# A change to a kernel

A Trainium2 kernel in Tile for eight cores. Each change is traced through the code before it is run; then its result is given, and at the end why.

## The inputs

From the reference program:

~~~python
D_MODEL = 1024
BATCH = 1
SEQ = 1024
DEPTH = 1
N_META = 16
GRID_W = 64
M_HEADS = 4
M_DV = 256
M_DK = 128
M_INNER = M_HEADS * M_DV
M_CONV = 3
M_CHUNK = 64
NA_HEADS = 8
NA_DH = 64
NA_INNER = NA_HEADS * NA_DH
NA_WIN_H_MAX = 8
NA_WIN_W = 16
NA_SEG_W = NA_WIN_W
NA_REGION_W = 2 * NA_WIN_W
N_BRANCH = 2
D_FF = 4 * D_MODEL
EPS = 1e-6
NEG_LOG_GATE = -1e9
OFF_MX = 0
OFF_MO = OFF_MX + M_INNER
OFF_MG = OFF_MO + M_INNER
OFF_Q = OFF_MG + 4 * M_HEADS
OFF_K = OFF_Q + NA_INNER
OFF_V = OFF_K + NA_INNER
OFF_G = OFF_V + NA_INNER
D_IN_PROJ = OFF_G + N_BRANCH * D_MODEL
kernel_name = "hybrid_mlstm_natten_block"
_first_inputs = setup_float32
_narrow_inputs = setup_float32
~~~

The reference program's inputs, by name, type and shape, before any split over the cores:

~~~text
x: bfloat16 [1, 1024, 1024]
meta_tokens: bfloat16 [16, 1024]
norm1_g: bfloat16 [1024]
w_in: bfloat16 [1024, 5648]
mlstm_conv_w: bfloat16 [3, 1, 1024]
mlstm_conv_b: bfloat16 [1024]
mlstm_wq: bfloat16 [4, 256, 128]
mlstm_wk: bfloat16 [4, 256, 128]
mlstm_gate_b: bfloat16 [4, 4]
mlstm_norm_g: bfloat16 [4, 256]
mlstm_skip: bfloat16 [1024]
na_q_norm_g: bfloat16 [64]
na_k_norm_g: bfloat16 [64]
na_rpb: bfloat16 [8, 15, 31]
na_meta_bias: bfloat16 [8, 16]
w_branch_a: bfloat16 [1024, 1024]
w_branch_b: bfloat16 [512, 1024]
w_out: bfloat16 [1024, 1024]
norm2_g: bfloat16 [1024]
w_ff1: bfloat16 [1024, 4096]
w_ff2: bfloat16 [4096, 1024]
~~~

## The kernel

This version passes the check below. Parts that the changes do not touch are left out, as marked.

~~~python
import numpy as np
import ml_dtypes
import concourse.bass as bass
import concourse.tile as tile
from concourse import mybir
from contextlib import ExitStack
BF = mybir.dt.bfloat16
F32 = mybir.dt.float32
ACT = mybir.ActivationFunctionType
ALU = mybir.AluOpType
AX = mybir.AxisListType
NEG = -1.0e30
RG = [list(range(8))]
OFF_O, OFF_G4, OFF_Q, OFF_K, OFF_V, OFF_G = 1024, 2048, 2064, 2576, 3088, 3600
# ... lines 15 to 46 left out
def kernel(tc: tile.TileContext, ins: dict, outs: list) -> None:
    nc = tc.nc
    pid = nc.partition_id()
    hh = pid // 2
    jj = pid % 2
    jd = pid // 4
    x = ins["x"][0]
    w_in = ins["w_in"].rearrange("(k p) n -> p k n", p=128)
    out = outs[0][0]
    ctab = nc.inline_tensor(_consts(), name="ctab")
    cbt = nc.inline_tensor(_consts_bf(), name="cbt")
    tz = nc.dram_tensor("rpb_pad", [15, 128], BF)
    with ExitStack() as es:
        P0 = es.enter_context(tc.sbuf_pool(name="P", bufs=1))
        WP = es.enter_context(tc.sbuf_pool(name="WP", bufs=11))
# ... lines 62 to 64 left out
        ps2 = es.enter_context(tc.psum_pool(name="ps2", bufs=1))
        P = fe.enter_context(tc.sbuf_pool(name="PF", bufs=1))
        T1 = fe.enter_context(tc.sbuf_pool(name="T1", bufs=1))
        T2 = fe.enter_context(tc.sbuf_pool(name="T2", bufs=2))
        def bank(dt=F32):
            return ps1.tile([128, 2048 // (4 if dt == F32 else 2)], dt, name="bk", tag="bk")
        def gbank():
            return psg.tile([128, 512], F32, name="gk", tag="gk")
        eps6 = P0.tile([128, 1], F32, name="eps6")
        nc.gpsimd.memset(eps6[:], 1e-6)
# ... lines 75 to 81 stand in the diff
        xr2 = [big((128, 4, 1024)) for _ in range(2)]
        xt = []
        def load_x(t):
# ... lines 85 to 93 stand in the diff
        nc.scalar.dma_start(out=xsm[17:18, :], in_=x[bass.ds(512 - jj, 1), :])
        load_x(1)
        w_tm = P.tile([128, 8, 196], BF, name="w_tm")
# ... lines 97 to 114 stand in the diff
        nc.sync.dma_start(out=wq[:], in_=ins["mlstm_wq"].rearrange("h (c p) d -> p (h c) d", p=128))
        nc.sync.dma_start(out=wk[:], in_=ins["mlstm_wk"].rearrange("h (c p) d -> p (h c) d", p=128))
        B2 = P.tile([128, 14, 64], BF, name="B2")
        tzap = tz[:, :]
        for half in range(2):
            src = bass.AP(tensor=tzap.tensor, offset=tzap.offset + (1 - half) * 128, ap=[[1, 64], [128, 14], [1, 64]])
            nc.sync.dma_start(out=B2[half * 64:(half + 1) * 64, :, :], in_=src)
        vrow = P.tile([22, 128], BF, name="vrow")
        nc.gpsimd.dma_start(out=vrow[8:14, :], in_=ins["mlstm_conv_w"].rearrange("w o (c p) -> (w o c) p", p=128))
        nc.gpsimd.dma_start(out=vrow[14:16, :], in_=ins["mlstm_conv_b"].rearrange("(c p) -> c p", p=128))
        for r, nm in ((20, "na_q_norm_g"), (21, "na_k_norm_g")):
            for e in range(2):
                nc.gpsimd.dma_start(out=vrow[r:r + 1, e * 64:(e + 1) * 64], in_=ins[nm].rearrange("(o d) -> o d", o=1))
        nc.gpsimd.dma_start(out=vrow[0:8, :], in_=ins["norm2_g"].rearrange("(k p) -> k p", p=128))
        nc.gpsimd.dma_start(out=vrow[16:18, :], in_=ins["mlstm_skip"].rearrange("(c p) -> c p", p=128))
        nc.gpsimd.dma_start(out=vrow[18:20, :], in_=ins["mlstm_norm_g"].rearrange("h (c p) -> (h c) p", p=128))
        gbB = P.tile([128, 4], BF, name="gbB")
        with nc.allow_non_contiguous_dma(reason="gate bias to every partition"):
            nc.gpsimd.dma_start(out=gbB[:], in_=ins["mlstm_gate_b"].rearrange("(o g) h -> o (g h)", o=1).partition_broadcast(128).rearrange("p o g -> p (o g)"))
        onesF = P.tile([128, 128], F32, name="onesF")
        nc.gpsimd.memset(onesF[:], 1.0)
        mhalf = P0.tile([128, 16], F32, name="mhalf")
        nc.gpsimd.memset(mhalf[:], -0.5)
        wav = ins["w_branch_a"].rearrange("(k p) n -> p k n", p=128)
        wbv = ins["w_branch_b"].rearrange("(k p) n -> p k n", p=128)
        wov = ins["w_out"].rearrange("(k p) n -> p k n", p=128)
        w1v = ins["w_ff1"].rearrange("(k p) n -> p k n", p=128)
        w2v = ins["w_ff2"].rearrange("(k p) n -> p k n", p=128)
        def wload(pool, src, shape=(128, 8, 512), **kw):
            t = pool.tile(list(shape), BF, **(kw or dict(name="wbig", tag="wbig")))
            nc.sync.dma_start(out=t[:], in_=src)
            return t
        xTt = [big((128, 4, 1024)) for _ in range(2)]
# ... lines 148 to 154 stand in the diff
        def rsqrt(dst, src, n, mul, eps, pp=128):
            nc.vector.tensor_scalar(dst, src, mul, eps, op0=ALU.mult, op1=ALU.add)
            powm(dst, n, pp)
        def rsqrt_act(dst, src, scale, bias, pp=128):
            nc.scalar.activation(dst, src, ACT.Sqrt, scale=scale, bias=bias)
# ... lines 160 to 166 stand in the diff
        nc.vector.tensor_copy(g1[:], ptv[:, 0:8])
        xsT = P.tile([128, 8, 18], BF, name="xsT")
        ms = P.tile([128, 8], F32, name="ms")
        epx = P.tile([128, 8], F32, name="epx")
        rsx = P.tile([128, 8], F32, name="rsx")
        ssx = P.tile([128, 9], F32, name="ssx")
# ... lines 173 to 183 stand in the diff
                else:
                    nc.vector.tensor_scalar(dst, pt[:, 512:1024], g1[:, k:k + 1], None, op0=ALU.mult)
        def x_sq(t):
            src = xt[t // 2][:, t % 2, :]
            j1 = T2.tile([128, 1024], BF, name="sqa", tag="cva")
            if t % 2 == 0:
                nc.scalar.activation(j1[:], src, ACT.Square, accum_out=ssx[:, t:t + 1])
            else:
                nc.vector.tensor_tensor_reduce(out=j1[:], in0=src, in1=src, scale=1.0, scalar=0.0, op0=ALU.mult, op1=ALU.add, accum_out=ssx[:, t:t + 1])
        def x_stats(th):
# ... lines 194 to 200 stand in the diff
        vmx = P.tile([16, 64], BF, name="vmx")
# ... lines 202 to 211 stand in the diff
                nc.vector.tensor_scalar(sv, sv, 1.0 / 64, 1e-6, op0=ALU.mult, op1=ALU.add)
# ... lines 213 to 220 stand in the diff
            return qk
        pqs = {}
        def tm_mm(u):
            pq = gbank()
            pq3 = pq[:, 0:392].rearrange("p (t n) -> p t n", t=2)
            for t in range(2):
                o0 = (2 * u + t) * 128
# ... lines 228 to 240 stand in the diff
            for t in range(2):
                nc.tensor.transpose(ptk[0:64, t * 128:(t + 1) * 128], qk[:, t, 0:64], identB)
                nc.tensor.transpose(ptk[0:64, 256 + t * 128:256 + (t + 1) * 128], qk[:, t, 64:128], identB)
            nc.scalar.activation(qT[:, u * 256:(u + 1) * 256].rearrange("p (b c) -> p b c", c=64)[:, :, ::-1],
                                 ptk[0:64, 0:256].rearrange("p (b c) -> p b c", c=64), ACT.Copy, scale=gqs[:])
# ... lines 246 to 294 stand in the diff
            nc.tensor.matmul(pqm[0:16, 0:196], lhsT=xsT[:, k, 0:16], rhs=w_tm[:, k, :], start=(k == 0), stop=(k == 7))
# ... lines 296 to 338 stand in the diff
        nc.gpsimd.memset(LF[:], 0.0)
        nc.gpsimd.memset(LI[:], 0.0)
        nc.gpsimd.memset(LP[:], 0.0)
        nc.vector.tensor_copy(LI[:].rearrange("p (d t) -> p t d", d=2)[:, 1:9, :], gi[:, 1:9, :])
        nc.vector.tensor_tensor(out=LI[:, 0:1], in0=gi[:, 0:1, 0], in1=ct[:, C_MP:C_MP + 1], op=ALU.add)
        nc.vector.tensor_tensor(out=xmT[:, 0, 1:513], in0=pm0[:], in1=rsB[:], op=ALU.mult)
        nc.vector.scalar_tensor_tensor(out=LF[:].rearrange("p (d t) -> p t d", d=2)[:, 1:9, :], in0=gf[:, 1:9, :], scalar=0.0, in1=gt[:, 1:9, :], op0=ALU.min, op1=ALU.subtract)
        nc.vector.scalar_tensor_tensor(out=LF[0:16, 0:1], in0=gf[0:16, 0:1, 0], scalar=0.0, in1=gt[0:16, 0:1, 0], op0=ALU.min, op1=ALU.subtract)
        cs = P.tile([128, 64], F32, name="cs")
        nc.vector.tensor_tensor_scan(out=LP[:, 1:10], data0=LF[:, 0:9], data1=LF[:, 0:9], initial=0.0, op0=ALU.add, op1=ALU.bypass)
# ... lines 349 to 354 stand in the diff
            nc.tensor.matmul(pb[:, d * 32:(d + 1) * 32], lhsT=onesF[:], rhs=LP[:, d * 32:(d + 1) * 32], start=False, stop=True)
        nc.vector.tensor_tensor(out=xmT[:, 1, 1:513], in0=pm1[:], in1=rsB[:], op=ALU.mult)
        ac = P.tile([128, 64], F32, name="ac")
        nc.vector.tensor_tensor(out=ac[:], in0=LI[:], in1=pb[:, 0:64], op=ALU.subtract)
        bc = P.tile([128, 64], F32, name="bc")
        nc.scalar.activation(bc[:], pb[:, 0:64], ACT.Copy)
        def o_mm(c):
            pmt = bank()
            for k in range(8):
                nc.tensor.matmul(pmt[:], lhsT=w_o[:, k, c * 128:(c + 1) * 128], rhs=xTk(k, bass.ds(jj * 512, 512)), start=(k == 0), stop=(k == 7))
            return pmt
        oT = P.tile([128, 2, 512], BF, name="oT")
        def o_post(c, pmt):
            t = T2.tile([128, 512], F32, name="cva", tag="cva")
            nc.vector.tensor_tensor(out=t[:], in0=pmt[:], in1=rsB[:], op=ALU.mult)
            nc.scalar.activation(oT[:, c, :], t[:], ACT.Tanh, scale=0.5)
        xo = P.tile([128, 2, 512], BF, name="xo")
        xmm = P.tile([128, 2, 16], BF, name="xmm")
        def conv_mm(src, c, n):
            pc = bank()
            for w in range(3):
                nc.tensor.matmul(pc[:, 0:n], lhsT=dgw[:, 2 * w + c, :], rhs=src[:, c, w:w + n], start=(w == 0), stop=(w == 2))
            a1 = T2.tile([128, 512], F32, name="cva", tag="cva")
            nc.vector.tensor_scalar(a1[:, 0:n], pc[:, 0:n], V(14 + c), None, op0=ALU.add)
            th = T1.tile([128, 512], F32, name="cvt", tag="cvt")
            nc.scalar.activation(th[:, 0:n], a1[:, 0:n], ACT.Tanh, scale=0.5)
            return a1, th
# ... lines 382 to 387 stand in the diff
        nc.vector.tensor_copy(aR[:], par[0:64, 0:128])
        cmx = P.tile([64, 1], F32, name="cmx")
        nc.vector.tensor_reduce(out=cmx[:], in_=aR[:], axis=AX.X, op=ALU.max)
        at = conv_mm(xmT, 0, 512)
        pcm = gbank()
# ... lines 393 to 403 left out
        at = conv_mm(xmT, 1, 512)
# ... lines 405 to 426 left out
        at = [conv_mm(xms, c, 16) for c in range(1)]
        conv_fin(xmm, 0, 16, at[0])
        at = conv_mm(xms, 1, 16)
# ... lines 430 to 433 left out
        vv = P.tile([128, 5, 257], BF, name="vv")
# ... lines 435 to 475 left out
        em = P.tile([128, 8], F32, name="em")
        ao = P.tile([128, 8], F32, name="ao")
# ... lines 478 to 483 left out
        ABt = P.tile([128, 2, 512], F32, name="ABt")
        QS = 0.5 * (128 ** -0.5)
        pqq = bank()
        for c in range(2):
            nc.tensor.matmul(pqq[:], lhsT=wq[:, c, :], rhs=xo[:, c, :], start=(c == 0), stop=(c == 1))
        pkk = bank()
        for c in range(2):
            nc.tensor.matmul(pkk[:], lhsT=wk[:, c, :], rhs=xo[:, c, :], start=(c == 0), stop=(c == 1))
        for d in range(2):
            pA = gbank()
            for i in range(4):
                nc.tensor.matmul(pA[:, i * 128:(i + 1) * 128], lhsT=oh[:, d * 4 + i:d * 4 + i + 1].to_broadcast([64, 128]), rhs=A[:], start=True, stop=True)
            nc.vector.tensor_copy(ABt[:, d, :], pA[:])
        nc.scalar.activation(em[:], em[:], ACT.Exp, scale=-1.0)
        Cm = P.tile([128, 257], F32, name="Cm")
        nc.vector.tensor_scalar(Cm[:], pCm[:, 0:257], flg[:, 1:2], None, op0=ALU.mult)
        qt = P.tile([128, 512], BF, name="qt")
# ... lines 501 to 506 stand in the diff
            nc.scalar.activation(wt[:], ABt[:, d, :], ACT.Exp, scale=-1.0, bias=bnd[:, d:d + 1])
            t = P.tile([128, 512], BF, name=f"qw{d}")
            nc.vector.tensor_tensor(out=t[:], in0=qt[:], in1=wt[:], op=ALU.mult)
            qw.append(t)
        xq = P0.tile([128, 8, 128], BF, name="xq")
        xqr = P.tile([128, 128], F32, name="xqr")
        nc.gpsimd.tensor_copy(xqr[:], rsB[:].rearrange("p (a b) -> p a b", b=128)[:, bass.ds(pid % 4, 1), :].rearrange("p a b -> p (a b)"))
        for e in range(2):
            nc.gpsimd.tensor_tensor(out=xq[:, 4 * e:4 * e + 4, :], in0=xTt[e][:, :, bass.ds(pid * 128, 128)], in1=xqr[:].unsqueeze(1).to_broadcast([128, 4, 128]), op=ALU.mult)
# ... lines 516 to 518 left out
        cm = ct[:, C_CM:C_CM + 64]
# ... lines 520 to 530 left out
        for n in range(4):
            nc.gpsimd.tensor_copy(vhalf[0:64, n, :], vna[0:64, 4 + n, :])
        gT = P0.tile([128, 16, 128], BF, name="gT")
        ob = P0.tile([128, 8, 64], BF, name="ob")
        nst = {}
        def na1(u):
            r = 2 * u
            r0 = min(max(r - 4, 0), 8)
            nk = 576 if r in (4, 6, 8, 10) else 512
            n = nk + 16
            pS = ps2.tile([128, 1024], F32, name="pS", tag="pS")
            ql = qT[:, u * 128:(u + 1) * 128]
            nc.tensor.matmul(pS[:, 0:512], lhsT=ql, rhs=kT[:, 16 + r0 * 64:16 + r0 * 64 + 512], start=True, stop=True)
# ... lines 544 to 549 stand in the diff
            nc.vector.tensor_scalar(mx[:], mx[:], -1.0, None, op0=ALU.mult)
            pr = T2.tile([128, 592], BF, name="pr")
            rs = T2.tile([128, 1], F32, name="rs")
            nc.scalar.activation(pr[:, 0:n], sc[:, 0:n], ACT.Exp, bias=mx[:], accum_out=rs[:])
            nst[u] = (pr, rs, r0, nk, n)
        def na2(u):
            pr, rs, r0, nk, n = nst[u]
            nc.vector.reciprocal(rs[:], rs[:])
            pT = bank(BF)
            for b in range(4):
                nc.tensor.transpose(pT[:, b * 128:(b + 1) * 128], pr[:, b * 128:(b + 1) * 128], identB)
            m = n - 512
            nc.tensor.transpose(pT[0:m, 512:640], pr[:, 512:n], identB)
            pTs = T2.tile([128, 640], BF, name="pTs")
            nc.vector.tensor_copy(pTs[:, 0:512], pT[:, 0:512])
            nc.scalar.activation(pTs[0:m, 512:640], pT[0:m, 512:640], ACT.Copy)
            nst[u] = (pTs, rs, r0, nk, m)
        def na3(u):
            pTs, rs, r0, nk, m = nst[u]
            po = bank()
            for b in range(4):
                nc.tensor.matmul(po[:, 0:64], lhsT=pTs[:, b * 128:(b + 1) * 128], rhs=vna[:, r0 // 2 + b, :], start=(b == 0), stop=False)
            vl = vhalf[0:m, u - 2, :] if nk == 576 else vmx[:]
            nc.tensor.matmul(po[:, 0:64], lhsT=pTs[0:m, 512:640], rhs=vl, start=False, stop=True)
            nc.scalar.activation(ob[:, u, :], po[:, 0:64], ACT.Copy, scale=rs[:])
        def gates(i):
            pg = gbank()
            for n in range(2):
                nn = 2 * i + n
# ... lines 579 to 620 stand in the diff
            hs = T1.tile([128, 256], F32, name="hs")
            hss = T2.tile([128, 1], F32, name="hss")
            nc.scalar.activation(hs[:], h[:], ACT.Square, accum_out=hss[:])
            nc.gpsimd.tensor_scalar(hss[:], hss[:], 1.0 / 256, 1e-6, op0=ALU.mult, op1=ALU.add)
            powm(hss[:], 1)
            mst[tb] = (h, hss)
        def m2b(tb):
            h, hss = mst[tb]
            hn = T2.tile([128, 256], BF, name="hn")
            nc.vector.tensor_scalar(hn[:], h[:], hss[:], None, op0=ALU.mult)
            mst[tb] = hn
        def m3(tb):
            hn = mst[tb]
            pth = bank(BF)
# ... lines 635 to 691 stand in the diff
        nc.vector.tensor_scalar(gh[:, 0:2], vf[:, 18:20], 0.5, None, op0=ALU.mult)
        nc.vector.tensor_scalar(gh[:, 2:4], vf[:, 16:18], 0.25, None, op0=ALU.mult)
        zz = []
        for c in range(2):
# ... lines 696 to 709 stand in the diff
            nc.vector.scalar_tensor_tensor(out=ys[:, 0, :, c, :], in0=oT[:, c, :].rearrange("p (b t) -> p b t", b=4), scalar=1.0,
                                           in1=z[:].rearrange("p (b t) -> p b t", b=4), op0=ALU.add, op1=ALU.mult)
            nc.gpsimd.tensor_copy(ys[:, 1, :, c, :], ys[:, 0, :, c, :])
        rA = P0.tile([128, 8, 256], BF, name="rA")
        rB = P0.tile([128, 8, 64], BF, name="rB")
        with tc.collective(replica_groups=RG, shared_outs=[rA[:], rB[:]], sems=2) as cc:
# ... lines 716 to 723 stand in the diff
            cc.wait_inc(sb, ib, acquire=[rB[:]])
        gates(7)
# ... lines 726 to 728 left out
        W2 = es.enter_context(tc.sbuf_pool(name="W2", bufs=1, reuse_waits="tile"))
        x_own = W2.tile([128, 1024], BF, name="x_own")
        nc.scalar.dma_start(out=x_own[:], in_=x[bass.ds(pid * 128, 128), :])
        w1 += [wload(WP, w1v[:, :, i * 512:(i + 1) * 512]) for i in range(2, 6)]
        w1 += [wload(W2, w1v[:, :, i * 512:(i + 1) * 512], name=f"w1_{i}") for i in range(6, 8)]
        ya = W2.tile([128, 4, 256], BF, name="ya")
        nc.vector.tensor_copy(ya[:], rA[:].rearrange("p (h j) f -> p h j f", j=2)[:, :, bass.ds(jd, 1), :].rearrange("p h j f -> p h (j f)"))
        mixT = W2.tile([128, 8, 128], BF, name="mixT")
        ta_ = []
        for i in range(2):
            paa = bank()
# ... lines 740 to 748 left out
        ybT = W2.tile([128, 4, 128], BF, name="ybT")
        nc.vector.tensor_copy(ybT[:].rearrange("p a b -> p (a b)"), pyb[:])
        for i in range(2):
            pbb = bank()
# ... lines 753 to 756 left out
            nc.vector.scalar_tensor_tensor(out=tb_[:], in0=gT[:, 8 + i * 4:12 + i * 4, :].rearrange("p n t -> p (n t)"), scalar=1.0, in1=pbb[:], op0=ALU.add, op1=ALU.mult)
            nc.vector.tensor_tensor(out=mixT[:, i * 4:(i + 1) * 4, :].rearrange("p n t -> p (n t)"), in0=ta_[i][:], in1=tb_[:], op=ALU.add)
        w2 = {}
        w2s = lambda q, s: w2v[:, s * 16:(s + 1) * 16, q * 256:(q + 1) * 256]
        for i, (q, s) in enumerate([(q, s) for q in range(4) for s in range(2)]):
            if i < 5:
                w2[q, s] = wload(W2, w2s(q, s), (128, 16, 256), name=f"w2_{i}")
# ... lines 764 to 786 stand in the diff
            for n in range(4):
                for k in range(8):
                    nc.tensor.matmul(pz[:, n * 128:(n + 1) * 128], lhsT=w1[i][:, k, n * 128:(n + 1) * 128], rhs=hnT[:, k, :], start=(k == 0), stop=(k == 7))
# ... lines 790 to 792 left out
        rO2 = [W2.tile([128, 2, 8, 256], BF, name=f"rO{q}", tag=f"w1_{q + 6}") for q in range(2)]
        rO = [rO2[q // 2][:, q % 2] for q in range(4)]
        of = W2.tile([128, 4, 256], BF, name="of")
        with tc.collective(replica_groups=RG, shared_outs=rO, sems=4) as cc:
            incs = []
            for q in range(4):
# ... lines 799 to 805 stand in the diff
            nc.scalar.dma_start(out=out[:, q * 256:(q + 1) * 256].rearrange("(r p) f -> p r f", p=128), in_=rO[q])
~~~

## The check

Each version is built for the chip and then run in the instruction-level simulator with its race detector on. The run must end, and the outputs must be finite and agree with the reference within bounds. A version can fail by a data race, a semaphore race, a deadlock, NaN or inf, wrong values, a read of memory that it has not written, or a refusal by the build. The simulator fills memory that was never written with NaN and refuses most reads of bytes that still belong to an earlier tile. Tile gives a tile its slot at its first write; tiles of one tag take their slots in the order in which the code first writes them, while other ready work may be reordered; a deadlock over slots is found when the kernel is built. The race detector takes semaphore waits and drains, with what follows from them, as order. Queue order serves between TensorE's matmuls and transposes, except in the row-tile case below; on another engine it does not order a compute instruction's write after an earlier compute instruction's read, whatever the distance. It also counts as data races, when nothing orders them, two engines on one PSUM bank and 32-partition quadrant, reads included; two matmuls from different row tiles of one tiling mode into one bank and quadrant; and two Pool instructions in which different Q7 cores both read or both write the same 16 partitions, the cores being counted from each operand's start partition. A wait on an engine's compute instruction covers its earlier compute instructions. Most reads of SBUF or PSUM bytes last written under another tensor's name are refused, padding included.

## Change 1, to the kernel above

~~~diff
--- before.py
+++ after.py
@@ -75,7 +75,7 @@
         rpad = P.tile([15, 128], BF, name="rpad")
         nc.gpsimd.memset(rpad[:], 0.0)
         cb = P0.tile([128, 256], BF, name="cb")
-        nc.scalar.dma_start(out=cb[:], in_=cbt[:, :])
+        nc.sync.dma_start(out=cb[:], in_=cbt[:, :])
         identB = cb[:, 0:128]
         revB = cb[:, 128:256]
         big = lambda shape: WP.tile(list(shape), BF, name="wbig", tag="wbig")
@@ -85,9 +85,9 @@
             a = xr2[t // 2][:, (t % 2) * 2:(t % 2) * 2 + 2, :]
             nc.sync.dma_start(out=a, in_=x[t * 256:(t + 1) * 256, :].rearrange("(t p) d -> p t d", p=128))
             xt.append(a)
+        vrow1 = P.tile([8, 128], BF, name="vrow1")
+        nc.sync.dma_start(out=vrow1[:], in_=ins["norm1_g"].rearrange("(k p) -> k p", p=128))
         load_x(0)
-        vrow1 = P.tile([8, 128], BF, name="vrow1")
-        nc.scalar.dma_start(out=vrow1[:], in_=ins["norm1_g"].rearrange("(k p) -> k p", p=128))
         xsm = P.tile([18, 1024], BF, name="xsm")
         nc.scalar.dma_start(out=xsm[0:16, :], in_=ins["meta_tokens"][:, :])
         nc.scalar.dma_start(out=xsm[16:17, :], in_=x[0:1, :])
@@ -97,18 +97,18 @@
         w16 = P.tile([128, 8, 16], BF, name="w16")
         for s, off in enumerate((OFF_Q, OFF_K, OFF_V)):
             nc.sync.dma_start(out=w_tm[:, :, s * 64:(s + 1) * 64], in_=w_in[:, :, bass.ds(pid * 64 + off, 64)])
-        nc.scalar.dma_start(out=rpad[:, 48:79], in_=ins["na_rpb"][0])
+        nc.sync.dma_start(out=rpad[:, 48:79], in_=ins["na_rpb"][0])
         mbB = P.tile([128, 16], BF, name="mbB")
         nc.gpsimd.dma_start(out=mbB[:], in_=ins["na_meta_bias"][:, :].partition_broadcast(128).rearrange("p a b -> p (a b)"))
         load_x(2)
-        nc.scalar.dma_start(out=w16[:], in_=w_in[:, :, OFF_G4:OFF_G4 + 16])
+        nc.sync.dma_start(out=w16[:], in_=w_in[:, :, OFF_G4:OFF_G4 + 16])
         load_x(3)
         w_xo = big((128, 2, 8, 256))
         w_xm, w_o = w_xo[:, 0], w_xo[:, 1]
         nc.sync.dma_start(out=w_xm, in_=w_in[:, :, bass.ds(hh * 256, 256)])
         nc.sync.dma_start(out=tz[:, :], in_=rpad[:])
         ct = P0.tile([128, C_END], F32, name="ct")
-        nc.scalar.dma_start(out=ct[:], in_=ctab[:, :])
+        nc.sync.dma_start(out=ct[:], in_=ctab[:, :])
         nc.sync.dma_start(out=w_o, in_=w_in[:, :, bass.ds(hh * 256 + OFF_O, 256)])
         wq = P.tile([128, 2, 128], BF, name="wq")
         wk = P.tile([128, 2, 128], BF, name="wk")
@@ -148,7 +148,6 @@
         xTk = lambda k, sl: xTt[k // 4][:, k % 4, sl]
         wg = [wload(WP, w_in[:, :, OFF_G + i * 512:OFF_G + (i + 1) * 512]) for i in range(4)]
         wa = [wload(WP, wav[:, :, i * 512:(i + 1) * 512]) for i in range(2)]
-        warm = P.tile([128, 1], F32, name="warm")
         identF = ct[:, C_ID:C_ID + 128]
         def powm(dst, n, pp=128):
             nc.gpsimd.tensor_tensor(out=dst, in0=dst, in1=mhalf[0:pp, 0:n], op=ALU.pow)
@@ -160,7 +159,6 @@
             nc.vector.reciprocal(dst, dst)
         ms_ctx = ExitStack()
         ms_ctx.enter_context(tc.manual_schedule(engines={mybir.EngineType.PE, mybir.EngineType.Activation, mybir.EngineType.DVE}))
-        nc.scalar.activation(warm[:], eps6[:], ACT.Sqrt)
         ptv = bank(BF)
         nc.tensor.transpose(ptv[:, 0:8], vrow1[:], identB[0:8, 0:8])
         g1 = P0.tile([128, 8], F32, name="g1")
@@ -173,11 +171,13 @@
         rss = P.tile([18, 1], F32, name="rss")
         def x_blk(th, kk):
             pt = bank(BF)
+            for t in range(4):
+                T = 4 * th + t
+                for k2 in range(2):
+                    k = 2 * kk + k2
+                    nc.tensor.transpose(pt[:, k2 * 512 + t * 128:k2 * 512 + (t + 1) * 128], xt[T // 2][:, T % 2, k * 128:(k + 1) * 128], identB)
             for k2 in range(2):
                 k = 2 * kk + k2
-                for t in range(4):
-                    T = 4 * th + t
-                    nc.tensor.transpose(pt[:, k2 * 512 + t * 128:k2 * 512 + (t + 1) * 128], xt[T // 2][:, T % 2, k * 128:(k + 1) * 128], identB)
                 dst = xTk(k, slice(th * 512, (th + 1) * 512))
                 if k2 == 0:
                     nc.scalar.activation(dst, pt[:, 0:512], ACT.Copy, scale=g1[:, k:k + 1])
@@ -194,7 +194,7 @@
             hs_ = slice(4 * th, 4 * th + 4)
             nc.vector.tensor_scalar(ms[:, hs_], ssx[:, hs_], 1.0 / 1024, 1e-6, op0=ALU.mult, op1=ALU.add)
             nc.vector.tensor_scalar(epx[:, hs_], ms[:, hs_], 1e-6, None, op0=ALU.mult)
-            rsqrt_act(rsx[:, hs_], ms[:, hs_], 1.0, 0.0)
+            nc.gpsimd.tensor_tensor(out=rsx[:, hs_], in0=ms[:, hs_], in1=mhalf[:, 0:4], op=ALU.pow)
         qT = P.tile([64, 1024], BF, name="qT")
         kT = P.tile([64, 1040], BF, name="kT")
         vna = P.tile([128, 8, 64], BF, name="vna")
@@ -202,10 +202,10 @@
         vhalf = P.tile([80, 4, 64], BF, name="vhalf")
         G = P.tile([128, 9, 4], F32, name="G")
         nc.gpsimd.memset(G[:, 0, :], 0.0)
-        def qkv_post(pq, nt, pp, ep):
+        def post_a(pq, nt, pp, ep, nm):
             sq = T2.tile([128, 2, 128], F32, name="sqq")
             nc.scalar.activation(sq[0:pp, 0:nt, :], pq[0:pp, 0:nt, 0:128], ACT.Square)
-            st = T2.tile([128, 4], F32, name="stq")
+            st = P.tile([128, 4], F32, name=f"stq{nm}")
             sv = st[0:pp, 0:2 * nt]
             nc.vector.tensor_reduce(out=sv, in_=sq[0:pp, 0:nt, :].rearrange("p t (g d) -> p (t g) d", d=64), axis=AX.X, op=ALU.add)
             if ep is None:
@@ -213,8 +213,10 @@
             else:
                 nc.vector.scalar_tensor_tensor(out=sv.rearrange("p (t g) -> p t g", g=2), in0=sv.rearrange("p (t g) -> p t g", g=2),
                                                scalar=1.0 / 64, in1=ep.unsqueeze(2).to_broadcast([pp, nt, 2]), op0=ALU.mult, op1=ALU.add)
-            rsqrt_act(sv, sv, 1.0, 0.0)
-            qk = T2.tile([128, 2, 128], BF, name="qk")
+            powm(sv, 2 * nt, pp)
+            return sv
+        def post_b(pq, nt, pp, sv, nm):
+            qk = P.tile([128, nt, 128], BF, name=f"qk{nm}", tag="qk" if nt == 1 else f"qk{nm % 2}")
             nc.vector.tensor_tensor(out=qk[0:pp, 0:nt, :].rearrange("p t (g d) -> p t g d", d=64),
                                     in0=pq[0:pp, 0:nt, 0:128].rearrange("p t (g d) -> p t g d", d=64),
                                     in1=sv.rearrange("p (t g) -> p t g", g=2).unsqueeze(3).to_broadcast([pp, nt, 2, 64]), op=ALU.mult)
@@ -228,13 +230,17 @@
                 for k in range(8):
                     nc.tensor.matmul(pq3[:, t, :], lhsT=xTk(k, slice(o0, o0 + 128)), rhs=w_tm[:, k, :], start=(k == 0), stop=(k == 7))
             pqs[u] = pq3
-        def tm_post(u):
+        svs = {}
+        def tm_a(u):
+            svs[u] = post_a(pqs[u], 2, 128, epx[:, 2 * u:2 * u + 2], u)
+        def tm_g(u):
             pq3 = pqs[u]
-            qk = qkv_post(pq3, 2, 128, epx[:, 2 * u:2 * u + 2])
+            rb = rsx[:, 2 * u:2 * u + 2].unsqueeze(2)
+            nc.vector.tensor_tensor(out=G[:, 1 + 2 * u:3 + 2 * u, :], in0=pq3[:, :, 192:196], in1=rb.to_broadcast([128, 2, 4]), op=ALU.mult)
             for t in range(2):
                 nc.scalar.activation(vna[:, 2 * u + t, :], pq3[:, t, 128:192], ACT.Copy, scale=rsx[:, 2 * u + t:2 * u + t + 1])
-            nc.vector.tensor_tensor(out=G[:, 1 + 2 * u:3 + 2 * u, :], in0=pq3[:, :, 192:196], in1=rsx[:, 2 * u:2 * u + 2].unsqueeze(2).to_broadcast([128, 2, 4]), op=ALU.mult)
-            pqs[u] = qk
+        def tm_b(u):
+            pqs[u] = post_b(pqs[u], 2, 128, svs[u], u)
         def tm_tr(u):
             qk = pqs[u]
             ptk = bank(BF)
@@ -246,49 +252,60 @@
             nc.vector.tensor_scalar(kT[:, 16 + u * 256:16 + (u + 1) * 256], ptk[0:64, 256:512], V(21, 64), None, op0=ALU.mult)
         for kk in range(4):
             x_blk(0, kk)
+        x_sq(0)
+        x_sq(1)
+        x_sq(2)
+        x_sq(3)
+        x_stats(0)
         ptv = bank(BF)
         nc.tensor.transpose(ptv[:, 0:22], vrow[:], identB[0:22, 0:22])
+        nc.vector.tensor_copy(w_tm[:, :, 192:196], w16[:].rearrange("p k (g h) -> p k g h", h=4)[:, :, :, bass.ds(hh, 1)].rearrange("p k g h -> p k (g h)"))
         vf = P0.tile([128, 22], F32, name="vf")
         nc.vector.tensor_copy(vf[:], ptv[:, 0:22])
         V = lambda c, p=128: vf[0:p, c:c + 1]
         gqs = P.tile([64, 1], F32, name="gqs")
         nc.vector.tensor_scalar(gqs[:], V(20, 64), 0.125, None, op0=ALU.mult)
-        nc.vector.tensor_copy(w_tm[:, :, 192:196], w16[:].rearrange("p k (g h) -> p k g h", h=4)[:, :, :, bass.ds(hh, 1)].rearrange("p k g h -> p k (g h)"))
-        dgw = P.tile([128, 6, 128], BF, name="dgw")
-        for w in range(6):
-            nc.gpsimd.tensor_scalar(dgw[:, w, :], identB, V(8 + w), None, op0=ALU.mult)
         tm_mm(0)
-        for t in range(4):
-            x_sq(t)
-        x_stats(0)
-        tm_mm(1)
+        tm_a(0)
         j1 = T2.tile([128, 1024], BF, name="sqa", tag="cva")
         nc.scalar.activation(j1[0:18, :], xsm[:], ACT.Square, accum_out=ssx[0:18, 8:9])
-        rsqrt_act(rss[:], ssx[0:18, 8:9], 1.0 / 1024, eps6[0:18, :])
-        tm_post(0)
+        rsqrt(rss[:], ssx[0:18, 8:9], 1, 1.0 / 1024, 1e-6, 18)
+        tm_mm(1)
+        x_blk(1, 0)
+        tm_a(1)
+        tm_g(0)
+        x_blk(1, 1)
+        tm_b(0)
+        x_blk(1, 2)
+        tm_g(1)
+        x_blk(1, 3)
+        tm_b(1)
         nc.vector.tensor_scalar(xsm[:], xsm[:], rss[:], None, op0=ALU.mult)
-        x_blk(1, 0)
-        x_blk(1, 1)
-        tm_post(1)
-        x_blk(1, 2)
-        x_blk(1, 3)
         tm_tr(0)
+        x_sq(4)
+        x_sq(5)
         pts = bank(BF)
         for k in range(8):
             nc.tensor.transpose(pts[:, k * 18:(k + 1) * 18], xsm[:, k * 128:(k + 1) * 128], identB[0:18, 0:18])
         nc.vector.tensor_tensor(out=xsT[:], in0=pts[:, 0:144].rearrange("p (k t) -> p k t", t=18),
                                 in1=g1[:].unsqueeze(2).to_broadcast([128, 8, 18]), op=ALU.mult)
-        for t in range(4, 8):
-            x_sq(t)
+        x_sq(6)
+        x_sq(7)
         x_stats(1)
+        tm_mm(2)
+        tm_tr(1)
+        dgw = P.tile([128, 6, 128], BF, name="dgw")
+        for w in range(6):
+            nc.vector.tensor_scalar(dgw[:, w, :], identB, V(8 + w), None, op0=ALU.mult)
+        tm_mm(3)
+        tm_a(2)
         rso = P.tile([128, 4], F32, name="rso")
         nc.vector.tensor_copy(rso[:], rsx[:, bass.ds(jj * 4, 4)])
         rsD = T1.tile([128, 4, 128], F32, name="rsD", tag="cvt")
         nc.vector.tensor_tensor(out=rsD[:], in0=identF.unsqueeze(1).to_broadcast([128, 4, 128]), in1=rso[:].unsqueeze(2).to_broadcast([128, 4, 128]), op=ALU.mult)
-        tm_mm(2)
-        tm_tr(1)
-        tm_post(2)
-        tm_mm(3)
+        xms = P.tile([128, 2, 21], BF, name="xms")
+        xmT = P.tile([128, 2, 514], BF, name="xmT")
+        nc.gpsimd.memset(xms[:], 0.0)
         pqm = bank()
         pqm3 = pqm[:, 0:196].rearrange("p (t n) -> p t n", t=1)
         for k in range(8):
@@ -296,43 +313,41 @@
         pvm = bank()
         for k in range(8):
             nc.tensor.matmul(pvm[64:80, 0:64], lhsT=xsT[:, k, 0:16], rhs=w_tm[:, k, 128:192], start=(k == 0), stop=(k == 7))
-        xms = P.tile([128, 2, 21], BF, name="xms")
-        xmT = P.tile([128, 2, 514], BF, name="xmT")
-        nc.gpsimd.memset(xms[:], 0.0)
         pms = bank()
         for c in range(2):
             for k in range(8):
                 nc.tensor.matmul(pms[:, c * 18:(c + 1) * 18], lhsT=w_xm[:, k, c * 128:(c + 1) * 128], rhs=xsT[:, k, :], start=(k == 0), stop=(k == 7))
-        tm_post(3)
+        tm_g(2)
         nc.vector.tensor_copy(G[0:16, 0, :], pqm[0:16, 192:196])
+        tm_g(3)
         nc.vector.tensor_tensor(out=G[:], in0=G[:], in1=gbB[:].unsqueeze(1).to_broadcast([128, 9, 4]), op=ALU.add)
         gt = P.tile([128, 9, 2], F32, name="gt")
         gf = G[:].rearrange("p t (d g) -> p t d g", g=2)[:, :, :, 1]
         gi = G[:].rearrange("p t (d g) -> p t d g", g=2)[:, :, :, 0]
-        qkm = qkv_post(pqm3, 1, 16, None)
-        nc.vector.tensor_copy(vmx[:], pqm[0:16, 128:192])
-        nc.vector.tensor_copy(xms[:, :, 1:19], pms[:, 0:36].rearrange("p (c t) -> p c t", c=2))
-        nc.vector.tensor_copy(vhalf[64:80, :, :], pvm[64:80, 0:64].unsqueeze(1).to_broadcast([16, 4, 64]))
-        nc.gpsimd.tensor_copy(xmT[:, :, 0:1], xms[:, :, bass.ds(jj * 2 + 16, 1)])
-        nc.gpsimd.tensor_copy(xmT[:, :, 513:514], xms[:, :, bass.ds(jj * 2 + 18, 1)])
-        tm_tr(2)
-        prs = gbank()
-        nc.tensor.matmul(prs[:], lhsT=onesF[:], rhs=rsD[:].rearrange("p a b -> p (a b)"), start=True, stop=True)
-        rsB = P.tile([128, 512], F32, name="rsB")
-        nc.scalar.activation(rsB[:], prs[:], ACT.Copy)
         nc.scalar.activation(gt[:], gf, ACT.Abs)
         nc.scalar.activation(gt[:], gt[:], ACT.Exp, scale=-1.0)
         nc.scalar.activation(gt[:], gt[:], ACT.Ln, bias=1.0)
+        tm_a(3)
+        svm = post_a(pqm3, 1, 16, None, "m")
+        tm_b(2)
+        nc.vector.tensor_copy(xms[:, :, 1:19], pms[:, 0:36].rearrange("p (c t) -> p c t", c=2))
+        nc.gpsimd.tensor_copy(xmT[:, :, 0:1], xms[:, :, bass.ds(jj * 2 + 16, 1)])
+        nc.gpsimd.tensor_copy(xmT[:, :, 513:514], xms[:, :, bass.ds(jj * 2 + 18, 1)])
+        nc.vector.tensor_copy(vhalf[64:80, :, :], pvm[64:80, 0:64].unsqueeze(1).to_broadcast([16, 4, 64]))
+        prs = ps2.tile([128, 1024], F32, name="pS", tag="pS")[:, 0:512]
+        nc.tensor.matmul(prs, lhsT=onesF[:], rhs=rsD[:].rearrange("p a b -> p (a b)"), start=True, stop=True)
+        rsB = P.tile([128, 512], F32, name="rsB")
+        nc.scalar.activation(rsB[:], prs, ACT.Copy)
         def xm_mm(c):
             pmt = bank()
             for k in range(8):
                 nc.tensor.matmul(pmt[:], lhsT=w_xm[:, k, c * 128:(c + 1) * 128], rhs=xTk(k, bass.ds(jj * 512, 512)), start=(k == 0), stop=(k == 7))
             return pmt
         pm0 = xm_mm(0)
-        tm_tr(3)
-        ptk = bank(BF)
-        nc.tensor.transpose(ptk[0:64, 0:16], qkm[0:16, 0, 64:128], identB[0:16, 0:16])
-        nc.vector.tensor_scalar(kT[:, 0:16], ptk[0:64, 0:16], V(21, 64), None, op0=ALU.mult)
+        tm_b(3)
+        qkm = post_b(pqm3, 1, 16, svm, "m")
+        nc.vector.tensor_copy(vmx[:], pqm[0:16, 128:192])
+        tm_tr(2)
         LF = P.tile([128, 64], F32, name="LF")
         LI = P.tile([128, 64], F32, name="LI")
         LP = P.tile([128, 64], F32, name="LP")
@@ -349,6 +364,7 @@
         nc.vector.tensor_tensor_scan(out=cs[:, 0:9], data0=LF[:, 32:41], data1=LF[:, 32:41], initial=0.0, op0=ALU.add, op1=ALU.bypass)
         nc.vector.tensor_scalar(LP[:, 32:41], cs[:, 0:9], cs[:, 8:9], -1.0, op0=ALU.subtract, op1=ALU.mult)
         pm1 = xm_mm(1)
+        tm_tr(3)
         pb = gbank()
         for d, tri in ((0, C_TF), (1, C_TB)):
             nc.tensor.matmul(pb[:, d * 32:(d + 1) * 32], lhsT=ct[:, tri:tri + 128], rhs=LF[:, d * 32:(d + 1) * 32], start=True, stop=False)
@@ -382,6 +398,9 @@
         def conv_fin(dst, c, n, at):
             nc.vector.scalar_tensor_tensor(out=dst[:, c, 0:n], in0=at[1][:, 0:n], scalar=1.0, in1=at[0][:, 0:n], op0=ALU.add, op1=ALU.mult)
         po0 = o_mm(0)
+        ptk = bank(BF)
+        nc.tensor.transpose(ptk[0:64, 0:16], qkm[0:16, 0, 64:128], identB[0:16, 0:16])
+        nc.vector.tensor_scalar(kT[:, 0:16], ptk[0:64, 0:16], V(21, 64), None, op0=ALU.mult)
         par = gbank()
         nc.tensor.transpose(par[0:64, 0:128], ac[:], identF)
         aR = P.tile([64, 128], F32, name="aR")
@@ -501,6 +520,15 @@
         nc.scalar.activation(qt[:], pqq[:], ACT.Copy, scale=QS)
         kt = P.tile([128, 512], BF, name="kt")
         nc.scalar.activation(kt[:], pkk[:], ACT.Copy, scale=0.5)
+        Et = [P.tile([128, 4, 512], BF, name=f"E{d}") for d in range(2)]
+        def e_make(i):
+            for d in range(2):
+                lo, hi = (i * 128, 512) if d == 0 else (0, (i + 1) * 128)
+                t = Et[d][:, i, :]
+                nc.scalar.activation(t[:, lo:hi], ABt[:, d, lo:hi], ACT.Exp, scale=-1.0, bias=ao[:, d * 4 + i:d * 4 + i + 1])
+                dg = t[:, i * 128:(i + 1) * 128]
+                sg = 1 if d == 0 else -1
+                nc.gpsimd.affine_select(out=dg, in_=dg, pattern=[[sg, 128]], compare_op=ALU.is_ge, fill=0.0, base=0, channel_multiplier=-sg)
         qw = []
         def qw_make(d):
             wt = P.tile([128, 512], BF, name=f"wt{d}")
@@ -544,6 +572,10 @@
             if nk == 576:
                 nc.tensor.matmul(pS[:, 512:576], lhsT=ql, rhs=kT[:, 16 + r0 * 64 + 512:16 + r0 * 64 + 576], start=True, stop=True)
             nc.tensor.matmul(pS[:, nk:n], lhsT=ql, rhs=kT[:, 0:16], start=True, stop=True)
+            nst[u] = (pS, r0, nk, n)
+        def na1b(u):
+            r = 2 * u
+            pS, r0, nk, n = nst[u]
             sc = T2.tile([128, 592], F32, name="sc")
             mx = T2.tile([128, 1], F32, name="mx")
             nc.vector.tensor_tensor_reduce(out=sc[:, 0:n], in0=pS[:, 0:n], in1=BT[r][:], scale=1.0, scalar=-3.0e38, op0=ALU.add, op1=ALU.max, accum_out=mx[:])
@@ -579,42 +611,38 @@
                 for k in range(8):
                     nc.tensor.matmul(pg[:, n * 128:(n + 1) * 128], lhsT=wg[nn // 4][:, k, (nn % 4) * 128:(nn % 4 + 1) * 128], rhs=xq[:, k, :], start=(k == 0), stop=(k == 7))
             nc.scalar.activation(gT[:, 2 * i:2 * i + 2, :], pg[:, 0:256].rearrange("p (n t) -> p n t", n=2), ACT.Tanh, scale=0.5)
-        PWt = [P.tile([128, 4, 512], BF, name=f"PW{d}") for d in range(2)]
-        Et = P.tile([128, 4, 512], BF, name="Et")
-        def s1(i):
+        def s_mm(i):
             psS = bank()
             nc.tensor.matmul(psS[:], lhsT=kt[:, i * 128:(i + 1) * 128], rhs=qt[:], start=True, stop=True)
+            return psS
+        def s_w(i, psS):
             for d in range(2):
                 lo, hi = (i * 128, 512) if d == 0 else (0, (i + 1) * 128)
-                t = Et[:, 2 * (i % 2) + d, :]
-                nc.scalar.activation(t[:, lo:hi], ABt[:, d, lo:hi], ACT.Exp, scale=-1.0, bias=ao[:, d * 4 + i:d * 4 + i + 1])
-                dg = t[:, i * 128:(i + 1) * 128]
-                sg = 1 if d == 0 else -1
-                nc.gpsimd.affine_select(out=dg, in_=dg, pattern=[[sg, 128]], compare_op=ALU.is_ge, fill=0.0, base=0, channel_multiplier=-sg)
-            return psS
-        def s2(i, psS):
-            for d in range(2):
-                lo, hi = (i * 128, 512) if d == 0 else (0, (i + 1) * 128)
-                nc.vector.tensor_tensor(out=PWt[d][:, i, lo:hi], in0=psS[:, lo:hi], in1=Et[:, 2 * (i % 2) + d, lo:hi], op=ALU.mult)
+                t = Et[d][:, i, lo:hi]
+                nc.vector.tensor_tensor(out=t, in0=psS[:, lo:hi], in1=t, op=ALU.mult)
         hT = P.tile([128, 2, 512], BF, name="hT")
         mst = {}
         def m1(tb):
             tsl = slice(tb * 128, (tb + 1) * 128)
-            h = T2.tile([128, 256], F32, name="hcur")
+            pns = []
             for d in range(2):
                 pn = bank()
                 srcs = range(0, tb + 1) if d == 0 else range(tb, 4)
                 for i in srcs:
-                    nc.tensor.matmul(pn[:, 0:257], lhsT=PWt[d][:, i, tsl], rhs=vv[:, i, :], start=(i == srcs[0]), stop=False)
+                    nc.tensor.matmul(pn[:, 0:257], lhsT=Et[d][:, i, tsl], rhs=vv[:, i, :], start=(i == srcs[0]), stop=False)
                 nc.tensor.matmul(pn[:, 0:257], lhsT=qw[d][:, tsl], rhs=CC[d][:], start=False, stop=True)
-                dn = T2.tile([128, 1], F32, name="dn")
-                nc.vector.tensor_scalar(dn[:], pn[:, 256:257], -1.0, em[:, d * 4 + tb:d * 4 + tb + 1], op0=ALU.mult, op1=ALU.max)
-                nc.vector.tensor_scalar(dn[:], pn[:, 256:257], dn[:], None, op0=ALU.max)
-                nc.vector.reciprocal(dn[:], dn[:])
-                if d == 0:
-                    nc.scalar.activation(h[:], pn[:, 0:256], ACT.Copy, scale=dn[:])
-                else:
-                    nc.vector.scalar_tensor_tensor(out=h[:], in0=pn[:, 0:256], scalar=dn[:], in1=h[:], op0=ALU.mult, op1=ALU.add)
+                pns.append(pn)
+            mst[tb] = pns
+        def m1b(tb):
+            pns = mst[tb]
+            h = T2.tile([128, 256], F32, name="hcur")
+            dn = T2.tile([128, 2], F32, name="dn")
+            for d in range(2):
+                nc.scalar.activation(dn[:, d:d + 1], pns[d][:, 256:257], ACT.Abs)
+            nc.vector.tensor_tensor(out=dn[:], in0=dn[:], in1=em[:].rearrange("p (d t) -> p d t", d=2)[:, :, tb], op=ALU.max)
+            nc.vector.reciprocal(dn[:], dn[:])
+            nc.scalar.activation(h[:], pns[0][:, 0:256], ACT.Copy, scale=dn[:, 0:1])
+            nc.vector.scalar_tensor_tensor(out=h[:], in0=pns[1][:, 0:256], scalar=dn[:, 1:2], in1=h[:], op0=ALU.mult, op1=ALU.add)
             mst[tb] = h
         def m2(tb):
             h = mst[tb]
@@ -635,57 +663,60 @@
             for c in range(2):
                 nc.tensor.transpose(pth[:, c * 128:(c + 1) * 128], hn[:, c * 128:(c + 1) * 128], identB)
             nc.scalar.activation(hT[:, :, tb * 128:(tb + 1) * 128], pth[:, 0:256].rearrange("p (c t) -> p c t", c=2), ACT.Copy)
+        e_make(0)
+        gates(0)
         na1(0)
-        b0 = s1(0)
-        b1 = s1(1)
+        b0 = s_mm(0)
+        e_make(1)
         qw_make(0)
-        s2(0, b0)
+        na1b(0)
+        b1 = s_mm(1)
+        gates(1)
+        s_w(0, b0)
+        e_make(2)
+        na1(1)
+        s_w(1, b1)
+        b0 = s_mm(2)
+        e_make(3)
+        qw_make(1)
         na2(0)
-        na1(1)
-        s2(1, b1)
-        b0 = s1(2)
-        qw_make(1)
-        gates(0)
-        b1 = s1(3)
-        s2(2, b0)
-        na3(0)
-        na2(1)
+        na1b(1)
+        b1 = s_mm(3)
+        gates(2)
+        s_w(2, b0)
         na1(2)
-        s2(3, b1)
+        s_w(3, b1)
         Cf = P.tile([128, 257], BF, name="Cf")
         Cb = P.tile([128, 257], BF, name="Cb")
         cin = rC[:, bass.ds(hh * 2 + (1 - jj), 1), :].rearrange("p o f -> p (o f)")
-        gates(1)
         nc.vector.scalar_tensor_tensor(out=Cf[:], in0=cin, scalar=flg[:, 0:1], in1=Cm[:], op0=ALU.mult, op1=ALU.add)
         nc.vector.tensor_scalar(Cb[:], cin, flg[:, 1:2], None, op0=ALU.mult)
         CC = [Cf, Cb]
-        m1(0)
-        na3(1)
-        na2(2)
-        m2(0)
-        na1(3)
-        m1(1)
-        m2b(0)
-        na3(2)
-        na2(3)
-        m2(1)
-        m3(0)
-        gates(2)
-        na1(4)
-        m1(2)
-        m2b(1)
-        na3(3)
-        na2(4)
-        m2(2)
-        m3(1)
-        gates(3)
-        na1(5)
-        m1(3)
-        m2b(2)
-        na3(4)
-        na2(5)
-        m2(3)
+        def period(u, mm=(), fin=(), sq=None, nrm=None, tr=None, g=None):
+            na2(u - 1)
+            na3(u - 2)
+            na1b(u)
+            if u < 7:
+                na1(u + 1)
+            if tr is not None:
+                m3(tr)
+            for tb in fin:
+                m1b(tb)
+            for tb in mm:
+                m1(tb)
+            if sq is not None:
+                m2(sq)
+            if nrm is not None:
+                m2b(nrm)
+            if g is not None:
+                gates(g)
+        period(2, mm=(0,), g=3)
+        period(3, fin=(0,), mm=(1,), sq=0)
+        period(4, fin=(1,), mm=(2,), sq=1, nrm=0)
+        period(5, fin=(2,), mm=(3,), sq=2, nrm=1, tr=0)
+        period(6, fin=(3,), sq=3, nrm=2, tr=1, g=4)
         m3(2)
+        m2b(3)
         ysend = P0.tile([128, 8, 256], BF, name="ysend")
         ys = ysend[:].rearrange("p (a b) (c t) -> p a b c t", a=2, c=2)
         gh = P.tile([128, 4], F32, name="gh")
@@ -696,14 +727,8 @@
             z = T2.tile([128, 512], BF, name="z")
             nc.vector.tensor_scalar(z[:], xo[:, c, :], gh[:, 2 + c:3 + c], None, op0=ALU.mult)
             zz.append(z)
-        gates(4)
-        na1(6)
-        m2b(3)
-        na3(5)
+        period(7, g=5)
         m3(3)
-        na2(6)
-        gates(5)
-        na1(7)
         for c in range(2):
             z = zz[c]
             nc.vector.scalar_tensor_tensor(out=z[:], in0=hT[:, c, :], scalar=gh[:, c:c + 1], in1=z[:], op0=ALU.mult, op1=ALU.add)
@@ -716,8 +741,8 @@
             sa, sb = cc.sems
             ia = cc.remote_dma_broadcast_einops(rA[:], ysend[:], remote_sem=sa, rearrange="R p S t -> S p R t")
             cc.wait_inc(sa, ia, acquire=[rA[:]])
+            na2(7)
             na3(6)
-            na2(7)
             gates(6)
             na3(7)
             ib = cc.remote_dma_broadcast_einops(rB[:], ob[:], remote_sem=sb, rearrange="R p S t -> S p R t")
@@ -764,23 +789,25 @@
             else:
                 w2[q, s] = wload(WP, w2s(q, s), (128, 16, 256))
         h2 = W2.tile([128, 1024], F32, name="h2")
+        h2b = W2.tile([128, 1024], BF, name="h2b")
         h2s = P0.tile([128, 4], F32, name="h2s")
-        sqj = W2.tile([128, 512], BF, name="sqj")[:]
+        sqj = W2.tile([128, 512], BF, name="sqj")
+        hnT = W2.tile([128, 8, 128], BF, name="hnT")
         for i in range(2):
+            sl = slice(i * 512, (i + 1) * 512)
             po = bank()
             for k in range(8):
                 nc.tensor.matmul(po[:], lhsT=mixT[:, k, :], rhs=wo[i][:, k, :], start=(k == 0), stop=(k == 7))
-            nc.vector.scalar_tensor_tensor(out=h2[:, i * 512:(i + 1) * 512], in0=po[:], scalar=0.5, in1=x_own[:, i * 512:(i + 1) * 512], op0=ALU.mult, op1=ALU.add)
-            nc.scalar.activation(sqj, h2[:, i * 512:(i + 1) * 512], ACT.Square, accum_out=h2s[:, i:i + 1])
+            nc.vector.scalar_tensor_tensor(out=h2b[:, sl], in0=po[:], scalar=0.5, in1=x_own[:, sl], op0=ALU.mult, op1=ALU.add)
+            nc.vector.scalar_tensor_tensor(out=h2[:, sl], in0=po[:], scalar=0.5, in1=x_own[:, sl], op0=ALU.mult, op1=ALU.add)
+            nc.scalar.activation(sqj[:], h2[:, sl], ACT.Square, accum_out=h2s[:, i:i + 1])
+            pt = bank(BF)
+            for k in range(4):
+                nc.tensor.transpose(pt[:, k * 128:(k + 1) * 128], h2b[:, (4 * i + k) * 128:(4 * i + k + 1) * 128], identB)
+            nc.vector.tensor_tensor(out=hnT[:, 4 * i:4 * i + 4, :], in0=pt[:, 0:512].rearrange("p (k t) -> p k t", k=4), in1=vf[:, 4 * i:4 * i + 4].unsqueeze(2).to_broadcast([128, 4, 128]), op=ALU.mult)
         nc.vector.tensor_tensor(out=h2s[:, 2:3], in0=h2s[:, 0:1], in1=h2s[:, 1:2], op=ALU.add)
-        rsqrt(h2s[:, 2:3], h2s[:, 2:3], 1, 1.0 / 1024, 1e-6)
-        hn2 = W2.tile([128, 1024], BF, name="hn2")
-        nc.vector.tensor_scalar(hn2[:], h2[:], h2s[:, 2:3], None, op0=ALU.mult)
-        hnT = W2.tile([128, 8, 128], BF, name="hnT")
-        pt = bank(BF)
-        for k in range(8):
-            nc.tensor.transpose(pt[:, k * 128:(k + 1) * 128], hn2[:, k * 128:(k + 1) * 128], identB)
-        nc.vector.tensor_tensor(out=hnT[:], in0=pt[:].rearrange("p (k t) -> p k t", k=8), in1=vf[:, 0:8].unsqueeze(2).to_broadcast([128, 8, 128]), op=ALU.mult)
+        nc.vector.tensor_scalar(h2s[:, 2:3], h2s[:, 2:3], 1.0 / 1024, 1e-6, op0=ALU.mult, op1=ALU.add)
+        nc.vector.reciprocal(h2s[:, 3:4], h2s[:, 2:3])
         zT = W2.tile([128, 32, 128], BF, name="zT")
         for i in range(8):
             pz = bank()
@@ -799,7 +826,7 @@
                 pf = bank()
                 for k in range(32):
                     nc.tensor.matmul(pf[:, 0:256], lhsT=zT[:, k, :], rhs=w2[q, k // 16][:, k % 16, :], start=(k == 0), stop=(k == 31))
-                nc.vector.tensor_tensor(out=of[:, q, :], in0=pf[:, 0:256], in1=h2[:, q * 256:(q + 1) * 256], op=ALU.add)
+                nc.vector.scalar_tensor_tensor(out=of[:, q, :], in0=pf[:, 0:256], scalar=h2s[:, 3:4], in1=h2[:, q * 256:(q + 1) * 256], op0=ALU.mult, op1=ALU.add)
                 inc = cc.remote_dma_broadcast_einops(rO[q], of[:, q, :], remote_sem=cc.sems[q], repeat="R p f -> S p R f")
                 cc.wait_inc(cc.sems[q], inc, acquire=[rO[q]])
         for q in range(4):
~~~

### Trace

1. The diff, in order.
 - Five loads move from the scalar queue to sync, with `vrow1` ahead of `load_x(0)`; `warm` and its Sqrt go.
 - `x_blk` swaps its loops (one `bk` bank). `x_stats` takes `rsx` from Pool pow.
 - `qkv_post` splits into `post_a` (`stq*`) and `post_b` (tags `qk0`, `qk1`, `qk`); `tm_post` into `tm_a`, `tm_g`, `tm_b`.
 - The front end is reordered; `dgw` goes to DVE; `prs` goes to tag `pS`.
 - `ptk` for the meta keys moves behind `po0`.
 - `Et` becomes two `[128,4,512]` tiles; `PWt` goes.
 - `na1` splits into `na1`/`na1b`, `m1` into `m1`/`m1b`, `s1`/`s2` into `e_make`/`s_mm`/`s_w`; `period` sequences them.
 - In the FFN, `hnT` comes from unnormalised `h2b`, and `h2s[:, 3:4]` scales `pf`.

2. Loads. `rpad` is memset by Pool, then filled and read into `tz` by sync. Same-queue DMAs are not ordered by the Trainium skill's DMA page, so the order must be a completion wait; Tile derives it from the `rpad` and `tz` accesses. `vrow1` has its own slot in `P`, written before `transpose(ptv[:, 0:8], vrow1[:], ...)`.

3. `x_blk`. For `kk`=0, the writes are t=0: columns 0 and 512, up to t=3: 384 and 896. All 1024 are written before ACT reads 0:512 and DVE reads 512:1024. Do the two readers collide in one bank? Tile's bank tracker orders any two engines on a bank of one tensor.

4. Pow operands. `mhalf` is `[128,16]` F32 of -0.5. `x_stats` takes 4 columns, `powm(sv, 4, 128)` four, the meta call `[0:16, 0:2]`, and `rss` `[0:18, 0:1]`. All are in SBUF and start at partition 0, so each Pool core stays on its own partitions. `rsqrt(rss[:], ...)` adds 1e-6 on DVE before the pow, so nothing zero is raised to -0.5.

5. Tags in `post_b`. Does `nm % 2` fail for `nm="m"`? The conditional takes `"qk"` when `nt == 1`, so it is never evaluated. `qk0` serves u=0 and u=2: `tm_tr(0)` reads it before `tm_b(2)`. `qk1`: `tm_tr(1)` precedes `tm_b(3)`. Do the `stq` tiles share a slot? `qw{d}` tiles, both live in the bufs=1 pool, show that the given name separates tiles.

6. `gk` banks. `tm_mm(0)` and `tm_mm(1)` hold two, as before; both are read out by `tm_b(0)` and `tm_b(1)` before `tm_mm(2)`. `tm_mm(2)` and `tm_mm(3)` hold two until `tm_b(2)` and `tm_b(3)`, which precede `pb = gbank()`. `prs` no longer asks for a third. It uses `pS`, released by the `rsB` copy, long before `na1(0)`.

7. Front-end data order. The gate columns of `w_tm` are copied before `tm_mm(0)`. `epx[:, 0:4]` precedes `tm_a(0)` and `tm_a(1)`; `x_stats(1)` precedes `tm_a(2)`. `G` rows 1:3, 3:5, 5:7, 7:9 and row 0 are all written before the `gbB` add. In each u, `tm_g` precedes `tm_b`, which replaces `pqs[u]`. `vf` and `gqs` precede `tm_tr(0)` and `dgw`; `identB` times a per-partition F32 scalar is legal on DVE.

8. `bk` banks there. `pqm`, `pvm`, `pms` are held together, as before. `pm0` then needs a slot: the `xms` and `vhalf` copies come earlier on DVE and do not depend on `pm0`. `pqm` is freed by `post_b` and the `vmx` copy, also ahead of DVE's first use of `pm0`. `ptk` behind `po0` is drained by the `kT` write, and `na1(0)` reads `kT[:, 0:16]` much later.

9. `Et`. i=0: d=0 writes 0:512, d=1 writes 0:128. i=3: 384:512 and 0:512. `s_w` multiplies the same ranges in place, after the Pool diagonal mask (a tracked write). `m1(0)` reads d=0, i=0 and d=1, i=0..3 at columns 0:128; `m1(3)` reads d=0, i=0..3 and d=1, i=3 at 384:512. All lie inside written ranges, and `s_w(3, b1)` precedes `m1(0)`. The pool shrinks by 4096 bytes per partition.

10. Attention slots. `pS` has one slot: `na1(1)` follows `na1b(0)`, and inside `period(u)` `na1b(u)` precedes `na1(u + 1)`. `rs(2)` takes `rs(0)`'s slot; `na3(0)` is earlier in `period(2)`. `pr(2)` needs `na2(0)`, done. `pTs(u-1)` needs `na3(u-3)`, done one period earlier. After `period(7)`, `na2(7)`, `na3(6)`, `na3(7)` finish, and every `ob` column is written. Tuples match: four fields into `na1b`, five into `na2` and `na3`.

11. mLSTM slots (two each). `hcur(2)` in `period(5)` needs `m2b(0)`, in `period(4)`; `hcur(3)` needs `m2b(1)`, in `period(5)`. `hn(2)` in `period(6)` needs `m3(0)`, in `period(5)`; `hn(3)` needs `m3(1)`. `hss(2)` needs `m2b(0)`. Could the held `pns` pair deadlock? In `period(5)` two banks stay with `m1(2)` while `pT`, `po`, `pth` pass. Each is drained by copies ordered before `m1b(2)`, so one free slot suffices when slots come from the free pool; three `bk` slots are needed. Strict rotation would hurt, but Tile allocates from released slots. The slot count is in omitted lines; `pqm`, `pvm`, `pms` being held together already shows at least three.

12. Denominator. `max(|n|, em)` equals the old `max(n, max(-n, em))`. `em` viewed `p d t` at `tb` gives columns `tb` and `4 + tb`; `dn` is `[128,2]`. Both DVE inputs start at partition 0.

13. FFN. `h2b` is transposed 4 blocks per half, scaled by `vf[:, 0:8]`, the norm2 gain. Dropping r and applying `1/(ms + eps)` = r² after `w_ff2` is exact if the activation is a squared ReLU. The activation lines are left out, so this stays open. `pf` has tokens on partitions, matching `h2s[:, 3:4]`, and `h2` is added unscaled. `h2b` replaces `hn2` byte for byte.

14. Weighing. No printed line leads to a failure. The riskiest accesses are the `pns` banks held across periods, closed by the drains ahead of each `m1b`, and the r² scaling, which rests on an unprinted activation. The forecast is a pass.

Verdict before the run: it passes the check (chance of passing: 82 in 100).

### Result

The version passed the check.

## Why change 1 passed

A near version deadlocked:

~~~text
concourse.bass_interp.DeadlockException: Deadlock detected!
Tile wbig_809 (needed by I-810, InstDMACopy from kernel.py::145) is waiting for a slot of tag 'wbig' (without tag= or offset=, a tile's tag is its name) of pool 'WP' (bufs=11); all of that tag's slots are held by wbig_152, wbig_181, wbig_182, wbig_183, wbig_185, wbig_187, wbig_189, wbig_191, wbig_193, wbig_805, wbig_807.
Tile stq_525 (needed by I-526, InstTensorReduce from kernel.py::210) is waiting for a slot of tag 'stq' (without tag= or offset=, a tile's tag is its name) of pool 'T2' (bufs=2); all of that tag's slots are held by stq_459, stq_519.
[cut]
~~~

From that version to this one:

~~~diff
--- before.py
+++ after.py
@@ -203,8 +203,8 @@
         G = P.tile([128, 9, 4], F32, name="G")
         nc.gpsimd.memset(G[:, 0, :], 0.0)
-        def post_a(pq, nt, pp, ep):
+        def post_a(pq, nt, pp, ep, nm):
             sq = T2.tile([128, 2, 128], F32, name="sqq")
             nc.scalar.activation(sq[0:pp, 0:nt, :], pq[0:pp, 0:nt, 0:128], ACT.Square)
-            st = T2.tile([128, 4], F32, name="stq")
+            st = P.tile([128, 4], F32, name=f"stq{nm}")
             sv = st[0:pp, 0:2 * nt]
             nc.vector.tensor_reduce(out=sv, in_=sq[0:pp, 0:nt, :].rearrange("p t (g d) -> p (t g) d", d=64), axis=AX.X, op=ALU.add)
@@ -216,6 +216,6 @@
             powm(sv, 2 * nt, pp)
             return sv
-        def post_b(pq, nt, pp, sv):
-            qk = T2.tile([128, 2, 128], BF, name="qk")
+        def post_b(pq, nt, pp, sv, nm):
+            qk = P.tile([128, nt, 128], BF, name=f"qk{nm}", tag="qk" if nt == 1 else f"qk{nm % 2}")
             nc.vector.tensor_tensor(out=qk[0:pp, 0:nt, :].rearrange("p t (g d) -> p t g d", d=64),
                                     in0=pq[0:pp, 0:nt, 0:128].rearrange("p t (g d) -> p t g d", d=64),
@@ -233,5 +233,5 @@
         svs = {}
         def tm_a(u):
-            svs[u] = post_a(pqs[u], 2, 128, epx[:, 2 * u:2 * u + 2])
+            svs[u] = post_a(pqs[u], 2, 128, epx[:, 2 * u:2 * u + 2], u)
         def tm_g(u):
             pq3 = pqs[u]
@@ -241,5 +241,5 @@
                 nc.scalar.activation(vna[:, 2 * u + t, :], pq3[:, t, 128:192], ACT.Copy, scale=rsx[:, 2 * u + t:2 * u + t + 1])
         def tm_b(u):
-            pqs[u] = post_b(pqs[u], 2, 128, svs[u])
+            pqs[u] = post_b(pqs[u], 2, 128, svs[u], u)
         def tm_tr(u):
             qk = pqs[u]
@@ -329,5 +329,5 @@
         nc.scalar.activation(gt[:], gt[:], ACT.Ln, bias=1.0)
         tm_a(3)
-        svm = post_a(pqm3, 1, 16, None)
+        svm = post_a(pqm3, 1, 16, None, "m")
         tm_b(2)
         nc.vector.tensor_copy(xms[:, :, 1:19], pms[:, 0:36].rearrange("p (c t) -> p c t", c=2))
@@ -346,5 +346,5 @@
         pm0 = xm_mm(0)
         tm_b(3)
-        qkm = post_b(pqm3, 1, 16, svm)
+        qkm = post_b(pqm3, 1, 16, svm, "m")
         nc.vector.tensor_copy(vmx[:], pqm[0:16, 128:192])
         tm_tr(2)
~~~

The place most likely to break is `post_a`'s statistics tile. Its value must live until `post_b` multiplies by it, and the new order runs `tm_a(2)`, `tm_a(3)` and `svm = post_a(pqm3, 1, 16, None, "m")` before `tm_b(2)`. Three tiles are therefore live at once.

The near version wrote them as `st = T2.tile([128, 4], F32, name="stq")` in a pool with `bufs=2`. Its message says that `stq_525`, needed by `I-526`, an `InstTensorReduce`, waits while `stq_459` and `stq_519` hold both slots. By the order of the code those are the tiles of `tm_a(2)` and `tm_a(3)`, since `tm_b(0)` and `tm_b(1)`, which read the first two, stand earlier on DVE. The first release comes from `tm_b(2)`, which stands behind that reduce on DVE. `tc.manual_schedule` lists DVE, so the reduce cannot be overtaken. The waiting `wbig_809` is likely a consequence.

Here `st = P.tile([128, 4], F32, name=f"stq{nm}")`, with `u` or `"m"` passed in, gives each of the five calls its own tag. The repair also moves `qk` out of `T2`, but no printed line of the message names `qk`. The message itself states the rule: without `tag=` or `offset=` a tile's tag is its name. In the kernel before the change, `qkv_post` wrote and consumed the tile within one call, which protected it. The near version's deadlock is found by Tile at build, so no program reaches a chip.

The trace in hindsight. The deciding step is 5, which separates the `stq` tiles by name. It does not count the three tiles live before `tm_b(2)`, the reason for separate names.

Step 9 is false in "The pool shrinks by 4096 bytes per partition". That is only `Et` and `PWt`, 12288 to 8192. `P` also gains the `qk` tiles (1280) and five `stq` tiles (80) and loses `warm` (4), so unpadded it shrinks by 2740.

Step 11 rested on an unprinted `bk` count. The new order forces at least three slots, and the pass confirms at least three.

Step 13 left the activation open; the pass shows the r² scaling agrees with the reference within the check.

To carry over. When one helper is split into a producing and a consuming half under a manual schedule, count at each producer call how many tiles still wait for their consumer, that call's own included, and compare the largest count with the `bufs` of the tag that carries the value. Here it is two before `tm_b(0)`, which fits, and three before `tm_b(2)`, which does not.
